# A change to a kernel

A Trainium2 kernel in raw Bass. Each change is traced through the code before it is run; then its result is given, and at the end why.

## The inputs

From the reference program:

~~~python
D_MODEL = 1024
BATCH = 1
SEQ = 128
DEPTH = 4
DEC_BATCH = 1
DEC_SEQ = 256
PAST_LEN = 128
GRID_W = 64
N_MIXERS = 4
N_LAYERS_POOL = (DEPTH + 3) // 4
N_LAYERS_SSD = (DEPTH + 2) // 4
N_LAYERS_CONV = (DEPTH + 1) // 4
N_LAYERS_ATTN = DEPTH // 4
N_MOD = 6
EPS = 1e-6
POOL_WINDOWS = (2, 4, 8, 16)
POOL_GROUP = D_MODEL // len(POOL_WINDOWS)
SSD_D_INNER = 2 * D_MODEL
SSD_HEAD_DIM = 64
SSD_HEADS = SSD_D_INNER // SSD_HEAD_DIM
SSD_GROUPS = 8
SSD_STATE = 128
SSD_CONV = 3
SSD_CHUNK = 128
SSD_GN = SSD_GROUPS * SSD_STATE
SSD_CONV_DIM = SSD_D_INNER + 2 * SSD_GN
SSD_IN_DIM = SSD_D_INNER + SSD_CONV_DIM + 2 * SSD_HEADS
CONF_KERNEL = 31
ATTN_HEADS = 8
ATTN_KV_HEADS = 2
ATTN_HEAD_DIM = 128
ROPE_THETA = 10000.0
Q_BLOCK = 128
FFN_DIM = 2816
FFN_CONV = 3
kernel_name = 'hybrid_diffusion_prefix_trunk_step'
~~~

The reference program's inputs, by name, type and shape:

~~~text
x_prompt: float32 [1, 128, 1024]
x_sample: float32 [1, 256, 1024]
state_ssd: float32 [1, 1, 2, 32, 64, 128]
cache_k: float32 [1, 1, 128, 2, 128]
cache_v: float32 [1, 1, 128, 2, 128]
c: float32 [1, 1024]
c_ctx: float32 [1024]
w_mod: float32 [4, 1024, 6144]
b_mod: float32 [4, 6144]
norm_g: float32 [4, 4, 1024]
pool_w: float32 [1, 4, 256, 256]
pool_scale: float32 [1, 1024]
ssd_w_in: float32 [1, 1024, 6208]
ssd_conv_w: float32 [1, 3, 4096]
ssd_conv_b: float32 [1, 4096]
ssd_dt_bias: float32 [1, 2, 32]
ssd_a_log: float32 [1, 2, 32]
ssd_d: float32 [1, 2, 32]
ssd_norm_g: float32 [1, 2048]
ssd_w_out: float32 [1, 2048, 1024]
conf_w_in: float32 [1, 1024, 2048]
conf_b_in: float32 [1, 2048]
conf_dw: float32 [1, 31, 1024]
conf_dw_b: float32 [1, 1024]
conf_ln_g: float32 [1, 1024]
conf_ln_b: float32 [1, 1024]
conf_w_out: float32 [1, 1024, 1024]
conf_b_out: float32 [1, 1024]
attn_w_qkv: float32 [1, 1024, 1536]
attn_q_g: float32 [1, 128]
attn_k_g: float32 [1, 128]
attn_w_o: float32 [1, 1024, 1024]
ffn_w_in: float32 [4, 1024, 5632]
ffn_dw: float32 [4, 3, 5632]
ffn_dw_b: float32 [4, 5632]
ffn_w_out: float32 [4, 2816, 1024]
~~~

## The kernel

This version passes the check below. Parts that the changes do not touch are left out, as marked.

~~~python
from contextlib import ExitStack
import numpy as np
import concourse.bass as bass
from concourse import mybir
F32 = mybir.dt.float32
F32R = mybir.dt.float32r
BF16 = mybir.dt.bfloat16
ALU = mybir.AluOpType
ACT = mybir.ActivationFunctionType
AX = mybir.AxisListType
P = 128
D = 1024
KD = D // P
# ... lines 14 to 27 left out
INNER = 2048
SSD_HEADS, HEAD = 32, 64
GROUPS, STATE = 8, 128
HPG = SSD_HEADS // GROUPS
GW = HPG * HEAD
KI = INNER // P
CONV_TILES = KI + 2 * GROUPS
# ... lines 35 to 41 stand in the diff
CGAP_AT = [REACH, 2 * REACH + 1 + CTX]
CONVOLVED = CGAP - TAPS31 + 1
CONV_DVE = 3
CONV_PE = KD - CONV_DVE
# ... lines 46 to 57 left out
C_DWB, C_LNG, C_LNB, C_ALL = (C_BIN + k * KD for k in (2, 3, 4, 5))
AH, AKV, AD = 8, 2, 128
REP = AH // AKV
PAST = 128
# ... lines 62 to 66 left out
A_COS, A_SIN, A_PERM, A_G, A_V, A_ALL = 0, LAT, 2 * LAT, 2 * LAT + AD, 2 * LAT + AD + 2, 2 * LAT + AD + 2 + AKV * AD
SLOTS = 4
# ... lines 69 to 99 left out
        s.n0, s.conv0 = n, conv
# ... lines 101 to 114 left out
    slot, uses, before, last, count = [], [], [], {}, {}
# ... lines 116 to 124 left out
def build_trunk(nc, a, out):
    lin, order, owner, dve_at = plan()
    phases, mod_slot, mod_uses, mod_before = mod_plan()
    chunks = len(owner)
    with ExitStack() as ctx:
        def sb(name, shape, dt=F32, stack=ctx):
            return stack.enter_context(nc.sbuf_tensor(name, shape, dt))
        def sem(name):
            return ctx.enter_context(nc.semaphore(name))
# ... lines 134 to 137 left out
        stage = sb("stage", [P, 2, KD, P])
        raw = sb("raw", [P, SLOTS, WIDE])
        w_hi = sb("w_hi", [P, SLOTS, WIDE], F32R)
        w_lo = sb("w_lo", [P, SLOTS, WIDE], F32R)
# ... lines 142 to 147 stand in the diff
        tri = sb("tri", [P, 2, P])
        modc = sb("modc", [P, 2, 6, 2, KD])
        coef = sb("coef", [P, 2, 4, 2, KD])
        gains = sb("gains", [P, DEPTH, 4, KD])
# ... lines 152 to 184 left out
        with ExitStack() as part:
            mod_y = []
            for i, count in enumerate((2, 3, 2)):
                with ExitStack() as under:
                    m = sb(f"mod_y{i}", [P, count, 2 * D], F32, under)
                mod_y += [(m, k) for k in range(count)]
                sb(f"mod_y_under{i}", [P, KI, COLS], F32, part)
        with ExitStack() as part:
            zt = sb("zt", [P, KI, COLS], F32, part)
# ... lines 194 to 202 stand in the diff
            y_lo = sb("y_lo", [P, KI, COLS], F32R, part)
        with ExitStack() as part:
            conf_tab = sb("conf_tab", [P, C_ALL], F32, part)
            linear_half = sb("linear_half", [P, HALF_SLOTS, COLS], F32, part)
# ... lines 207 to 230 left out
        g_hi, g_lo = g[:, :, 0, :], g[:, :, 1, :]
        flat_mod = mod_raw[:, :, :].rearrange("p s n -> p (s n)")
        flat_gb = gb[:, :, :].rearrange("p s n -> p (s n)")
        flat_wk = wk[:, :, :].rearrange("p s n -> p (s n)")
# ... lines 235 to 250 stand in the diff
        ln_sq = flat_wk[:, 0:4 * CONVOLVED].rearrange("p (s n) -> p s n", s=4)
        ln_std = flat_stage[:, 0:CONVOLVED]
        ln_inv = flat_stage[:, 512:512 + CONVOLVED]
        pair = [ctx.enter_context(nc.psum_tensor(f"pair{i}", [P, 1024], F32)) for i in range(4)]
        def bank(i):
            return pair[i // 2][:, i % 2 * 512:(i % 2 + 1) * 512]
# ... lines 257 to 270 left out
        w_loaded = [sem(f"w_loaded{i}") for i in range(SLOTS)]
# ... lines 272 to 314 left out
        z_dt = sem("z_dt")
        dt_pe = sem("dt_pe")
        dt_act = sem("dt_act")
        xbc_ready = sem("xbc_ready")
        s_turned = sem("s_turned")
        s_copied = sem("s_copied")
# ... lines 321 to 330 stand in the diff
        s_taken = sem("s_taken")
        s_y = sem("s_y")
        s_out = sem("s_out")
        state_loaded = [sem(f"state_loaded{i}") for i in range(2)]
# ... lines 335 to 408 left out
        def steps():
            for g in range(GROUPS):
                for c in range(3):
                    yield g, c, 3 * g + c, 2 * g + c - 1
# ... lines 413 to 418 stand in the diff
            return [(0, 1), (0,), (1,)][c]
        def units():
            for h in range(AH):
                for c in range(3):
# ... lines 423 to 442 left out
        class Chain:
            def __init__(self, engine, semaphore):
                self.engine, self.sem, self.n = engine, semaphore, 0
            def did(self, ins):
                ins.then_inc(self.sem, 1)
                self.n += 1
                return self.n
            def wait(self, n=None):
                self.engine.wait_ge(self.sem, self.n if n is None else n)
        @block.sync
        def _(sp):
# ... lines 454 to 460 left out
            def load_to(n):
                while done[0] < n:
                    m = done[0]
                    s = owner[m]
                    if m >= SLOTS:
                        sp.wait_ge(w_low_pool, m - SLOTS + 1)
                        sp.wait_ge(w_low_dve, dve_at[m - SLOTS])
                    sp.dma_start(raw[:, m % SLOTS, 0:s.width], a[s.name][m - s.n0]).then_inc(w_loaded[m % SLOTS], 16)
                    done[0] += 1
            def load_gate(t):
# ... lines 471 to 473 left out
                sp.dma_start(gb[:, :, :].rearrange("p s n -> p (s n)"),
                             rows_dram[2 + t:3 + t, :].broadcast_to([P, 2 * D])).then_inc(gb_loaded, 16)
# ... lines 476 to 482 left out
            sp.dma_start(rowc[:, :], a["pool_scale"].broadcast_to([P, D])).then_inc(loaded0, 16)
# ... lines 484 to 489 left out
            for r in range(2):
                sp.wait_ge(row_stored[r], 16)
                sp.dma_start(row0[:, r, :, :].rearrange("p s n -> p (s n)"),
                             rows_dram[r:r + 1, :].broadcast_to([P, 2 * D])).then_inc(row0_loaded, 16)
# ... lines 494 to 611 left out
        def _(pool):
            done = [0]
            def low_to(n):
                while done[0] < min(n, chunks):
                    m = done[0]
                    w = low_split(owner[m])
                    pool.wait_ge(w_rounded, m + 1)
                    pool.tensor_tensor(w_lo[:, m % SLOTS, 0:w], raw[:, m % SLOTS, 0:w],
                                       w_hi[:, m % SLOTS, 0:w].bitcast(F32), ALU.subtract).then_inc(w_low_pool, 1)
                    done[0] += 1
            def unit_low(t, c):
                e, cols = event(t, c), slice(AT[c], AT[c] + P)
                pool.wait_ge(h_hi_ready, e + 1)
                pool.tensor_tensor(h_lo[:, 0:4, cols], stage[:, e % 2, 0:4, :], h_hi[:, 0:4, cols].bitcast(F32),
                                   ALU.subtract).then_inc(h_lo_pool, 1)
# ... lines 627 to 633 left out
            pool.memset(ident[:, :], 0.0).then_inc(consts, 1)
# ... lines 635 to 638 left out
            pool.memset(tri[:, :, :], 1.0).then_inc(tri_init, 1)
            pool.memset(ones[:, :], 1.0).then_inc(consts, 1)
            pool.wait_ge(consts, 4)
            pool.wait_ge(tri_init, 1)
            for d in range(2):
                sign = -1 if d else 1
                pool.affine_select(out=tri[:, d, :], in_=tri[:, d, :], compare_op=ALU.is_ge, fill=0.0, base=0,
                                   pattern=[[sign, P]], channel_multiplier=-sign).then_inc(consts, 1)
# ... lines 647 to 653 stand in the diff
                        h0 = d * SSD_HEADS + g * HPG
                        ins = pool.tensor_tensor(x_end[:, d, :].rearrange("p (h q) -> p h q", h=HPG), xt,
# ... lines 656 to 668 stand in the diff
                            cs = c_scaled[v % 2][:, d, :].rearrange("p (h i) -> p h i", h=HPG)
                            c0 = AT[c]
                            pool.tensor_tensor(cs, cs, xbc[:, KI + GROUPS + g, c0:c0 + P].unsqueeze(1).broadcast_to(
                                [P, HPG, P]), ALU.mult).then_inc(s_cs, 1)
# ... lines 673 to 679 stand in the diff
                        pool.tensor_tensor(ssd_sum, ssd_sq[:, 0, :], ssd_sq[:, 1, :], ALU.add).then_inc(y_sq_added, 1)
# ... lines 681 to 686 stand in the diff
                pool.wait_ge(mod_used, end_pieces(3)[-1] + 1)
                end = 0
                for k, (_, w, _) in enumerate(STREAMS):
                    pool.memset(glu[:, :, end:CGAP_AT[k]], 0.0)
# ... lines 691 to 699 left out
            def rope_pool():
                n0 = lin["qk"].n0
                pool.wait_ge(attn_loaded, 32)
                for i, t in enumerate(QK_ORDER):
                    low_to(n0 + i + 5)
                    pool.wait_ge(qk_normed, i + 1)
                    to = q_turned[:, t, :] if t < AH else k_all[:, t - AH, PAST:]
                    pool.tensor_tensor(to, qkv[:, t, LAT0:LAT0 + LAT], attn_tab[:, A_COS:A_COS + LAT],
                                       ALU.mult).then_inc(qk_cos, 1)
            low_to(lin["pool"].n0 + 2)
            transition(0, lin["ffn_in0"].n0)
# ... lines 711 to 717 stand in the diff
                if l == 2:
                    conf_pool()
                    low_to(lin["conf_out"].n0 + KD)
                    transition(4, lin["ffn_in2"].n0)
                if l == 3:
                    rope_pool()
                    low_to(lin["attn_out"].n0 + KD)
# ... lines 725 to 729 left out
        def _(act):
            done = [0]
            def round_to(n):
                while done[0] < min(n, chunks):
                    m = done[0]
                    w = owner[m].width
                    act.wait_ge(w_loaded[m % SLOTS], 16 * (m // SLOTS + 1))
                    if m >= SLOTS:
                        act.wait_ge(w_used, m - SLOTS + 1)
                    act.activation(w_hi[:, m % SLOTS, 0:w], raw[:, m % SLOTS, 0:w], ACT.Copy).then_inc(w_rounded, 1)
                    done[0] += 1
            def root(i):
                act.wait_ge(ssq_ready, i + 1)
                act.activation(std[:, i:i + 1], ssq[:, i:i + 1], ACT.Sqrt, scale=1.0 / D,
                               bias=eps_col[:, 0:1]).then_inc(std_ready, 1)
# ... lines 745 to 765 left out
            def unit_stage(t, c):
# ... lines 767 to 774 left out
                for k in range(4):
                    ins = act.activation(stage[:, e % 2, k, :], pair[3][:, k * P:(k + 1) * P], ACT.Identity,
                                         scale=coef[:, l % 2, part, s, k:k + 1],
                                         bias=modc[:, l % 2, SHIFT1 if part else SHIFT0, s, k:k + 1])
                ins.then_inc(stage_act, 1)
            def unit_high(t, c):
# ... lines 781 to 783 left out
                act.activation(h_hi[:, :, cols], stage[:, e % 2, :, :], ACT.Copy).then_inc(h_hi_ready, 1)
# ... lines 785 to 800 left out
            def copy_row(r):
# ... lines 802 to 804 left out
                act.activation(grow[:, r % 2, :], ROW_BANK[0:16, 0:P], ACT.Copy).then_inc(row_copied, 1)
# ... lines 806 to 808 left out
            def ffn_in(l):
                s = lin[f"ffn_in{l}"]
                p0 = l * PAIRS
                for j in range(FFN_TILES):
                    c, pr = s.conv0 + j, j // 2
                    if j % 2 == 0 and j:
                        act.wait_ge(gate_ready, p0 + pr)
                        act.activation(g_hi[:, pr - 1, :], gate[:, (pr - 1) % 2, :], ACT.Copy).then_inc(g_hi_ready, 1)
                    act.wait_ge(w_used, s.n0 + j + 1)
                    act.activation(acc[:, j % 4, :], tile_bank(j)[:, 0:COLS], ACT.Identity, scale=taps[:, l, j, 1:2],
                                   bias=taps[:, l, j, 3:4]).then_inc(acc_ready, 1)
# ... lines 820 to 826 left out
                act.activation(g_hi[:, PAIRS - 1, :], gate[:, (PAIRS - 1) % 2, :], ACT.Copy).then_inc(g_hi_ready, 1)
            def ssd_conv():
                s = lin["ssd_conv"]
                for j in range(CONV_TILES):
                    act.wait_ge(w_used, s.n0 + j + 1)
                    act.activation(xbc[:, j, :], tile_bank(j)[:, 0:COLS], ACT.Identity, scale=ssd_taps[:, j, 1:2],
                                   bias=ssd_taps[:, j, 3:4]).then_inc(acc_ready, 1)
# ... lines 834 to 846 left out
            def dt_prepare():
                act.activation(rowc[:, 960:1024], dt_rows[:, 1, :], ACT.Exp).then_inc(dt_act, 1)
                act.wait_ge(w_used, lin["ssd_dt"].n0 + 1)
                act.activation(dt_columns, bank(7)[0:NDT, 0:COLS], ACT.Copy).then_inc(evac, 1)
                round_to(lin["ssd_dt"].n0 + 5)
                z_evac(0)
                act.wait_ge(z_dt, 3)
# ... lines 854 to 891 stand in the diff
                    act.wait_ge(yz_ready, m + 1)
                    if m >= 4:
                        act.wait_ge(y_sq_added, m - 4 if m > 4 else 1)
# ... lines 895 to 901 stand in the diff
            def conf_mix():
                s = lin["conf_in"]
                act.wait_ge(conf_loaded, 16)
                def conv_evac(k):
                    m = CONV_DVE + k
                    act.wait_ge(pe_tap, k + 1)
                    act.activation(convolved[:, m, :], bank(4 + k % 2)[:, 0:CONVOLVED], ACT.Identity,
                                   bias=conf_tab[:, C_DWB + m:C_DWB + m + 1]).then_inc(pe_conv, 1)
# ... lines 910 to 938 left out
                act.activation(ln_std, bank(7)[:, 0:CONVOLVED], ACT.Sqrt, scale=1.0 / D,
                               bias=eps_col[:, 0:1]).then_inc(ln_std_ready, 1)
                for m in range(KD + 1):
                    if m < KD:
                        act.wait_ge(ln_scaled, m + 1)
                        act.activation(convolved[:, m, :], convolved[:, m, :], ACT.Silu,
                                       scale=conf_tab[:, C_LNG + m:C_LNG + m + 1],
                                       bias=conf_tab[:, C_LNB + m:C_LNB + m + 1]).then_inc(mid_ready, 1)
# ... lines 947 to 952 left out
            def qk_mix():
                s = lin["qk"]
                for i in range(QK + 1):
# ... lines 956 to 965 left out
                    if i:
# ... lines 967 to 969 left out
                        act.activation(qk_std[:, (i - 1) % 2, :], bank(6 + (i - 1) % 2)[:, 0:COLS], ACT.Sqrt, scale=1.0 / AD,
                                       bias=eps_col[:, 0:1]).then_inc(qk_std_ready, 1)
# ... lines 972 to 979 left out
            def attn_act():
                for u in range(3 * AH + 3):
                    if u < 3 * AH:
# ... lines 983 to 987 left out
                        act.activation(prob[:, u % 2, 0:w], bank(u % 2)[:, 0:w], ACT.Exp, scale=SCALE,
                                       bias=neg_max[:, u % 2:u % 2 + 1], accum_out=row_sum[:, u % 2:u % 2 + 1]
# ... lines 990 to 1051 left out
        def _(vec):
            ch = Chain(vec, dve)
            done = [0]
            units_made = [0]
            def low_to(n):
                while done[0] < min(n, chunks):
                    m = done[0]
                    s = owner[m]
                    w0, w1 = low_split(s), s.width
                    if w0 < w1:
                        vec.wait_ge(w_rounded, m + 1)
                        vec.tensor_tensor(w_lo[:, m % SLOTS, w0:w1], raw[:, m % SLOTS, w0:w1],
                                          w_hi[:, m % SLOTS, w0:w1].bitcast(F32), ALU.subtract).then_inc(w_low_dve, 1)
                    done[0] += 1
# ... lines 1066 to 1100 left out
            def weigh(t, c):
                e, s = event(t, c), STREAM[c]
                to = wk[:, e % 2, :]
# ... lines 1104 to 1168 left out
            def ffn_in(l):
                s = lin[f"ffn_in{l}"]
                p0 = l * PAIRS
                for j in range(FFN_TILES):
# ... lines 1173 to 1175 left out
                    vec.scalar_tensor_tensor(out=acc[:, j % 4, 1:COLS], in0=b[:, 0:COLS - 1], scalar=taps[:, l, j, 0:1],
                                             in1=acc[:, j % 4, 1:COLS], op0=ALU.mult, op1=ALU.add).then_inc(tap_first, 1)
                    if j % 2 == 0 and j:
                        vec.wait_ge(g_hi_ready, p0 + pr)
                        vec.tensor_tensor(g_lo[:, pr - 1, :], gate[:, (pr - 1) % 2, :], g_hi[:, pr - 1, :].bitcast(F32),
                                          ALU.subtract).then_inc(g_lo_ready, 1)
                    vec.wait_ge(tap_first, c + 1)
                    vec.scalar_tensor_tensor(out=acc[:, j % 4, 0:COLS - 1], in0=b[:, 1:COLS], scalar=taps[:, l, j, 2:3],
                                             in1=acc[:, j % 4, 0:COLS - 1], op0=ALU.mult, op1=ALU.add).then_inc(conv_done, 1)
# ... lines 1185 to 1191 left out
                vec.tensor_tensor(g_lo[:, PAIRS - 1, :], gate[:, (PAIRS - 1) % 2, :], g_hi[:, PAIRS - 1, :].bitcast(F32),
                                  ALU.subtract).then_inc(g_lo_ready, 1)
            def ssd_conv():
                s = lin["ssd_conv"]
                for j in range(CONV_TILES):
# ... lines 1197 to 1199 left out
                    vec.scalar_tensor_tensor(out=xbc[:, j, 1:COLS], in0=b[:, 0:COLS - 1], scalar=ssd_taps[:, j, 0:1],
                                             in1=xbc[:, j, 1:COLS], op0=ALU.mult, op1=ALU.add).then_inc(tap_first, 1)
                    vec.wait_ge(tap_first, c + 1)
                    vec.scalar_tensor_tensor(out=xbc[:, j, 0:COLS - 1], in0=b[:, 1:COLS], scalar=ssd_taps[:, j, 2:3],
                                             in1=xbc[:, j, 0:COLS - 1], op0=ALU.mult, op1=ALU.add).then_inc(conv_done, 1)
                    low_to(s.n0 + j + 5)
                low_to(lin["ssd_z"].n0 + 4)
            def dt_prepare():
                n = [0]
                def link(ins):
                    n[0] += 1
                    ins.then_inc(z_dt, 1)
                    vec.wait_ge(z_dt, n[0])
                r, v, mag, e, q = (rowc[:, j * 192:(j + 1) * 192] for j in range(5))
                v3 = v.rearrange("p (c h) -> p c h", c=3)
                vec.wait_ge(dt_pe, 1)
# ... lines 1216 to 1219 left out
                vec.wait_ge(dt_act, 2)
                link(vec.tensor_scalar(r, e, 2.0, None, ALU.add))
                link(vec.reciprocal(r, r))
                link(vec.tensor_tensor(r, r, e, ALU.mult))
                link(vec.tensor_tensor(mag, r, r, ALU.mult))
                link(vec.tensor_scalar(q, mag, 1.0 / 15, None, ALU.mult))
                for k in (13, 11, 9, 7, 5, 3):
                    link(vec.scalar_tensor_tensor(out=q, in0=q, scalar=1.0 / k, in1=mag, op0=ALU.add, op1=ALU.mult))
                link(vec.scalar_tensor_tensor(out=q, in0=q, scalar=1.0, in1=r, op0=ALU.add, op1=ALU.mult))
# ... lines 1229 to 1249 stand in the diff
                ch.did(vec.tensor_tensor(skip, skip, ssd_cols[:, 1, :], ALU.add))
                ch.wait()
                def output(g, c, u):
                    vec.wait_ge(s_y, u + 1)
                    c0 = AT[c]
                    for t in range(2):
                        k = 2 * g + t
                        ins = vec.scalar_tensor_tensor(
                            out=xbc[:, k, c0:c0 + P], in0=xbc[:, k, c0:c0 + P], scalar=skip[:, k:k + 1],
                            in1=bank(4 + u % 2)[:, t * P:(t + 1) * P], op0=ALU.mult, op1=ALU.add)
                        if t:
                            ins.then_inc(s_out, 1)
                        else:
                            ch.did(ins)
                def take_state(g, c, u):
                    vec.wait_ge(s_state, u + 1)
                    if c == 0:
                        if g:
                            vec.wait_ge(state_stored, 16 * g)
                        vec.tensor_copy(state_new, bank(6).rearrange("p (d n) -> p d n", d=2)).then_inc(s_taken, 1)
                        return
                    d = c - 1
                    h0 = d * SSD_HEADS + g * HPG
                    if c == 1:
                        vec.wait_ge(state_loaded[g % 2], 16 * (g // 2 + 1))
                    if g:
                        vec.wait_ge(s_y, 3 * g)
                    n = ch.did(vec.tensor_tensor(
                        state1[:, d, :].rearrange("p (h q) -> p h q", h=HPG),
                        state0[:, g % 2, d, :].rearrange("p (h q) -> p h q", h=HPG),
                        full_decay[:, c, h0:h0 + HPG].unsqueeze(2).broadcast_to([P, HPG, HEAD]), ALU.mult))
                    ch.wait(n)
# ... lines 1282 to 1314 stand in the diff
                for step in ALL_STEPS[-SCAN_LAG:]:
                    output(*step[:3])
            def ssd_end():
                n0 = lin["ssd_out"].n0
                vec.wait_ge(s_out, 3 * GROUPS)
                vec.wait_ge(s_y, 3 * GROUPS)
                def y_low(m):
                    vec.wait_ge(y_hi_ready, m + 1)
                    vec.scalar_tensor_tensor(out=y_lo[:, m, :], in0=xbc[:, m, :], scalar=ssd_cols[:, 2, m:m + 1],
                                             in1=y_hi[:, m, :].bitcast(F32), op0=ALU.mult, op1=ALU.subtract
                                             ).then_inc(y_lo_ready, 1)
                for m in range(KI):
# ... lines 1327 to 1334 stand in the diff
                vec.wait_ge(conf_loaded, 16)
                ch.did(vec.tensor_tensor(ident4[:, :], ident[:, 0:LANES], ident[:, LANES:2 * LANES], ALU.add))
                for q in range(2, QUARTER):
                    ch.wait()
                    ch.did(vec.tensor_tensor(ident4[:, :], ident4[:, :], ident[:, q * LANES:(q + 1) * LANES], ALU.add))
                ch.wait()
# ... lines 1341 to 1348 left out
                for group in CONV_GROUPS:
                    size = len(group)
                    base = group[0] * TAPS31
                    for m in group:
                        vec.wait_ge(glu_ready, 1 + 2 * m + 2)
                        vec.tensor_scalar(convolved[:, m, :], glu[:, m, 0:CONVOLVED], conf_tab[:, m * TAPS31:m * TAPS31 + 1],
                                          conf_tab[:, C_DWB + m:C_DWB + m + 1], ALU.mult, ALU.add).then_inc(conf_tap, 1)
                    for k in range(1, TAPS31):
                        for m in group:
                            vec.wait_ge(conf_tap, base + size * (k - 1) + m - group[0] + 1)
                            vec.scalar_tensor_tensor(
                                out=convolved[:, m, :], in0=glu[:, m, k:k + CONVOLVED],
                                scalar=conf_tab[:, m * TAPS31 + k:m * TAPS31 + k + 1],
                                in1=convolved[:, m, :], op0=ALU.mult, op1=ALU.add).then_inc(conf_tap, 1)
                vec.wait_ge(ln_sum, 1)
                for m in range(KD):
                    vec.scalar_tensor_tensor(out=convolved[:, m, :], in0=bank(6)[:, 0:CONVOLVED], scalar=-1.0 / D,
                                             in1=convolved[:, m, :], op0=ALU.mult, op1=ALU.add).then_inc(ln_centred, 1)
# ... lines 1367 to 1383 left out
            def qk_mix():
                n0 = lin["qk"].n0
                vec.wait_ge(attn_loaded, 32)
                def rotate(i):
# ... lines 1388 to 1393 left out
                    to = q_turned[:, t, :] if t < AH else k_all[:, t - AH, PAST:]
                    vec.wait_ge(qk_cos, i + 1)
                    vec.wait_ge(qk_sin, i + 1)
                    vec.tensor_tensor(to, to, rot_sin[:, i % 2, :], ALU.add).then_inc(qk_turned, 1)
# ... lines 1398 to 1497 left out
        def _(ten):
# ... lines 1499 to 1501 left out
            def mod_piece(p):
# ... lines 1503 to 1507 left out
                to = mod_bank(i)
                for k in range(2):
                    for q in range(4):
                        ins = ten.matmul(to[32 * q:32 * q + 32, :], cond32[:, 2 * j + k, :], w[:, k, :, q, :],
                                         start=j == 0 and k == 0, stop=j == MOD_PIECES - 1 and k == 1,
                                         skip_group_check=True)
# ... lines 1514 to 1558 left out
            def out_part(hi, lo, k, n, c, first, last):
                cols = slice(AT[c], AT[c] + P)
                for half in range(2):
                    to = bank(2 * c + half)
# ... lines 1563 to 1611 left out
            def z_tiles(first, last):
                z = lin["ssd_z"]
                for m in range(first, last):
# ... lines 1615 to 1619 left out
                    tile(z_bank(m)[:, 0:COLS], z.n0 + m, P, slice(0, COLS)).then_inc(w_used, 1)
            def dt_prepare():
                dt = lin["ssd_dt"]
                chunk_ready(dt.n0)
                tile(bank(7)[0:NDT, 0:COLS], dt.n0, NDT, slice(0, COLS)).then_inc(w_used, 1)
                z_tiles(0, 1)
                ten.wait_ge(evac, EVAC_DT + 1)
                for c in range(3):
                    ins = ten.transpose(bank(6)[:, c * NDT:(c + 1) * NDT], dt_columns[:, AT[c]:AT[c] + P],
# ... lines 1629 to 1676 stand in the diff
                        ten.wait_ge(s_copied, u - 1)
                    b = bank(u % 2)
                    cols = slice(c0, c0 + P)
                    ten.transpose(b[:, 0:P], xbc[:, KI + g, cols], ident[:, :])
                    for t in range(2):
                        ten.transpose(b[:, (t + 1) * P:(t + 2) * P], xbc[:, 2 * g + t, cols], ident[:, :])
                    ten.matmul(b[:, 3 * P:], xbc[:, KI + g, cols], xbc[:, KI + GROUPS + g, cols],
                               start=True, stop=True).then_inc(s_turned, 1)
# ... lines 1685 to 1703 stand in the diff
                for j in range(CONV_TILES):
                    if j >= 4:
                        ten.wait_ge(conv_done, conv.conv0 + j - 3)
                    in_tile(conv, j, 1)
# ... lines 1708 to 1710 left out
                def ready(k):
                    ten.wait_ge(y_lo_ready, k + 1)
                    if k == KI - TAIL:
                        ten.wait_ge(y_sq_added, KI - 1)
                        for c in range(3):
                            ins = ten.matmul(bank(6)[:, c:c + 1], ssd_sum[:, AT[c]:AT[c] + P], ones[:, 0:1], start=True,
                                             stop=True, skip_group_check=True)
                        ins.then_inc(y_sum, 1)
# ... lines 1719 to 1725 stand in the diff
                in_start(3)
                def conv(k):
                    if k >= 2:
                        ten.wait_ge(pe_conv, k - 1)
# ... lines 1730 to 1769 left out
            def attn():
# ... lines 1771 to 1831 left out
                def values(h, c, u):
# ... lines 1833 to 1836 left out
                    if c:
                        rows = [attn_tab[:, A_V + kv.start:A_V + kv.stop], v_rows[:, 1, kv], v_rows[:, 2, kv]]
                    else:
                        rows = [v_rows[:, 0, kv]]
# ... lines 1841 to 1859 left out
            def pool_mix():
# ... lines 1861 to 1870 left out
                for k in range(KD):
# ... lines 1872 to 1874 left out
                    ten.matmul(bank(6 + k % 2)[:, 0:LAT0], h_rows[:, 0, ks], pool_m[:, g, 0:LAT0], start=True, stop=True,
                               skip_group_check=True)
# ... lines 1877 to 1886 left out
                for c in range(3):
# ... lines 1888 to 1892 left out
                    for g in range(4):
                        to = pair[c][:, g * 256:(g + 1) * 256]
# ... lines 1895 to 1943 left out
def lay_out(i):
# ... lines 1945 to 1968 left out
    halves = [t for p in range(KD) for t in (p, KD + p)]
# ... lines 1970 to 2016 left out
~~~

## The check

Each version is built for the chip and then run in the instruction-level simulator with its race detector on. The run must end, and the outputs must be finite and agree with the reference within bounds. A version can fail by a data race, a semaphore race, a deadlock, NaN or inf, wrong values, a read of memory that it has not written, or a refusal by the build. The simulator fills memory that was never written with NaN and refuses most reads of bytes that still belong to an earlier tile.

## Change 1, to the kernel above

~~~diff
--- before.py
+++ after.py
@@ -35,7 +35,10 @@
 NDT = 2 * SSD_HEADS
 SCAN_LAG = 2
 SCAN_SLOTS = SCAN_LAG + 1
-DT_DVE = 20
+DT_ADT = 18
+DT_DVE = DT_ADT + 2
+FAR = 2.0 ** 100
+DT_LEAST = 1e-37
 TAPS31 = 31
 REACH = TAPS31 // 2
 CGAP = REACH + CTX + REACH + 1 + LAT + REACH
@@ -142,6 +145,9 @@
         mod_raw = sb("mod_raw", [P, 2, 2 * D])
         gb = sb("gb", [P, 2, D])
         rowc = sb("rowc", [P, D])
+        with ExitStack() as part:
+            cum_rows = sb("cum_rows", [P, 3, P], F32R, part)
+            head_row = sb("head_row", [P, NDT], F32R, part)
         junk = sb("junk", [P, D], BF16)
         ident = sb("ident", [P, P])
         ones = sb("ones", [P, P])
@@ -194,9 +200,9 @@
             xbc = sb("xbc", [P, CONV_TILES, COLS], F32, part)
             state0 = sb("state0", [P, 2, 2, GW], F32, part)
             dtv = sb("dtv", [P, 3, NDT], F32, part)
-            adt = sb("adt", [P, 3, NDT], F32, part)
-            neg_cum = sb("neg_cum", [P, 3, NDT], F32, part)
-            back_cum = sb("back_cum", [P, 3, SSD_HEADS], F32, part)
+            shift = sb("shift", [P, 3, NDT], F32, part)
+            ident_r = sb("ident_r", [P, P], F32R, part)
+            outside = sb("outside", [P, 2, P], F32R, part)
         with ExitStack() as part:
             y_hi = sb("y_hi", [P, KI, COLS], F32R, part)
             sb("y_between", [P, KI, COLS], F32, part)
@@ -235,16 +241,17 @@
         flat_stage = stage[:, :, :, :].rearrange("p s k n -> p (s k n)")
         def by_dir(ap):
             return ap.rearrange("p (d n) -> p d n", d=2)
-        decay = [by_dir(flat_mod[:, k * 1024:(k + 1) * 1024]) for k in range(SCAN_SLOTS)]
+        decay = [flat_mod[:, k * 512:(k + 1) * 512] for k in range(SCAN_SLOTS)]
+        decay_back = [flat_mod[:, 1536 + k * 512:2048 + k * 512] for k in range(2)]
         c_scaled = [by_dir(flat_mod[:, 3072:4096]), by_dir(flat_gb[:, 1024:2048])]
-        turned = flat_gb[:, 0:1024].rearrange("p (u n) -> p u n", u=2)
-        x_dt = [by_dir(flat_wk[:, k * 512:(k + 1) * 512]) for k in range(SCAN_SLOTS)]
+        turned = [flat_gb[:, 0:512], flat_gb[:, 512:1024], flat_wk[:, 0:512]]
+        adt = flat_wk[:, 512:704].rearrange("p (c h) -> p c h", c=3)
+        log_dt = flat_wk[:, 704:896]
         x_end = by_dir(flat_wk[:, 1536:2048])
         state_new = by_dir(flat_stage[:, 0:512])
         to_end = flat_stage[:, 512:704].rearrange("p (c h) -> p c h", c=3)
         full_decay = flat_stage[:, 704:896].rearrange("p (c h) -> p c h", c=3)
         state1 = by_dir(flat_stage[:, 896:1408])
-        cb_mask = by_dir(flat_stage[:, 1408:1664])
         dt_columns = flat_stage[0:NDT, 1408:1408 + COLS]
         ssd_sq = flat_wk[:, 0:4 * COLS].rearrange("p (s n) -> p s n", s=4)
         ssd_sum = flat_stage[:, 0:COLS]
@@ -321,10 +328,10 @@
         s_cum = sem("s_cum")
         s_cexp = sem("s_cexp")
         s_seg = sem("s_seg")
-        s_seg_back = sem("s_seg_back")
+        s_sum = sem("s_sum")
+        s_rows = sem("s_rows")
         s_exp = sem("s_exp")
         s_w = sem("s_w")
-        s_xdt = sem("s_xdt")
         s_xend = sem("s_xend")
         s_cs = sem("s_cs")
         s_state = sem("s_state")
@@ -413,6 +420,8 @@
         ALL_STEPS = list(steps())
         def z_bank(m):
             return bank((2, 3, 7)[m % 3])
+        def seg_bank(u, d):
+            return bank((2, 3, 7)[(2 * u + d) % 3])
         def latent_step(v):
             return 3 * (v // 2) + 1 + v % 2
         def state_dirs(c):
@@ -647,7 +656,7 @@
             def scan_pool():
                 for g, c, u, v in steps():
                     pool.wait_ge(s_copied, u + 1)
-                    xt = turned[:, u % 2, P:P + GW].rearrange("p (h q) -> p h q", h=HPG)
+                    xt = turned[u % SCAN_SLOTS][:, P:P + GW].rearrange("p (h q) -> p h q", h=HPG)
                     if u:
                         pool.wait_ge(s_state, u)
                     for d in state_dirs(c):
@@ -656,13 +665,6 @@
                                                  to_end[:, c, h0:h0 + HPG].unsqueeze(2).broadcast_to([P, HPG, HEAD]),
                                                  ALU.mult)
                     ins.then_inc(s_xend, 1)
-                    if u >= SCAN_SLOTS:
-                        pool.wait_ge(s_y, u - SCAN_SLOTS + 1)
-                    for d in range(2):
-                        h0 = d * SSD_HEADS + g * HPG
-                        pool.tensor_tensor(x_dt[u % SCAN_SLOTS][:, d, :].rearrange("p (h q) -> p h q", h=HPG), xt,
-                                           dtv[:, c, h0:h0 + HPG].unsqueeze(2).broadcast_to([P, HPG, HEAD]),
-                                           ALU.mult).then_inc(s_xdt, 1)
                     if c:
                         for d in range(2):
                             pool.wait_ge(s_cexp, 2 * v + d + 1)
@@ -673,7 +675,7 @@
             def ssd_end():
                 n0 = lin["ssd_out"].n0
                 for m in range(KI):
-                    low_to(n0 + min(m + 3, KI))
+                    low_to(n0 + SLOTS + max(0, m - 6) // 2)
                     pool.wait_ge(y_sq_ready, m + 1)
                     if m == 1:
                         pool.wait_ge(state_stored, 16 * GROUPS)
@@ -681,6 +683,7 @@
                     elif m:
                         pool.wait_ge(y_sq_added, m - 1)
                         pool.tensor_tensor(ssd_sum, ssd_sum, ssd_sq[:, m % 4, :], ALU.add).then_inc(y_sq_added, 1)
+                low_to(n0 + KI)
             def conf_pool():
                 n0 = lin["conf_in"].n0
                 wait_out(pool, 3, 2)
@@ -711,7 +714,7 @@
             for l in range(DEPTH):
                 if l == 1:
                     low_to(lin["ssd_out"].n0 + SLOTS)
-                    pool.wait_ge(z_dt, DT_DVE)
+                    pool.wait_ge(dt_act, 5)
                     scan_pool()
                     ssd_end()
                     transition(2, lin["ffn_in1"].n0)
@@ -854,38 +857,34 @@
                 act.activation(rowc[:, 576:768], rowc[:, 384:576], ACT.Exp, scale=-1.0).then_inc(dt_act, 1)
                 for m in range(1, KI):
                     z_evac(m)
-                act.wait_ge(z_dt, DT_DVE - 1)
-                act.activation(to_end, to_end, ACT.Exp).then_inc(dt_act, 1)
-                act.activation(full_decay, full_decay, ACT.Exp).then_inc(dt_act, 1)
+                    if m == 3:
+                        act.wait_ge(z_dt, DT_ADT + 1)
+                        act.activation(log_dt, log_dt, ACT.Ln).then_inc(dt_act, 1)
+                    if m == 6:
+                        act.wait_ge(z_dt, DT_DVE)
+                        act.activation(to_end, to_end, ACT.Exp).then_inc(dt_act, 1)
+                        act.activation(full_decay, full_decay, ACT.Exp).then_inc(dt_act, 1)
+                        act.wait_ge(dt_pe, 3)
+                        act.activation(cum_rows[:, :, :], bank(4)[:, 0:3 * P].rearrange("p (c i) -> p c i", c=3),
+                                       ACT.Copy).then_inc(dt_act, 1)
             def scan_act():
                 for g, c, u, v in steps():
-                    act.wait_ge(s_turned, u + 1)
-                    if u >= 2:
-                        act.wait_ge(s_state, u - 1)
-                        act.wait_ge(s_xdt, 2 * (u - 1))
-                        act.wait_ge(s_w, 2 * (u - 2) + 2)
-                    act.activation(turned[:, u % 2, :], bank(u % 2), ACT.Copy).then_inc(s_copied, 1)
                     if c:
                         if v >= 2:
                             act.wait_ge(s_y, latent_step(v - 2) + 1)
                         for d in range(2):
                             act.wait_ge(s_cum, 2 * u + d + 1)
-                            act.activation(c_scaled[v % 2][:, d, :], bank(2 + d), ACT.Exp).then_inc(s_cexp, 1)
-                    if u >= SCAN_SLOTS:
-                        act.wait_ge(s_y, u - SCAN_SLOTS + 1)
-                    act.wait_ge(s_cum, 2 * u + 2)
-                    for h in range(HPG):
-                        hs = slice(h * P, (h + 1) * P)
-                        ins = act.activation(decay[u % SCAN_SLOTS][:, 1, hs], bank(3)[:, hs], ACT.Relu, scale=-1.0,
-                                             bias=back_cum[:, c, g * HPG + h:g * HPG + h + 1])
-                    ins.then_inc(s_seg_back, 1)
+                            act.activation(c_scaled[v % 2][:, d, :], seg_bank(u, d), ACT.Exp).then_inc(s_cexp, 1)
                     for d in range(2):
-                        if d:
-                            act.wait_ge(s_seg_back, u + 1)
-                        else:
-                            act.wait_ge(s_seg, u + 1)
-                        w = decay[u % SCAN_SLOTS][:, d, :]
-                        act.activation(w, w, ACT.Exp, scale=-1.0 if d else 1.0).then_inc(s_exp, 1)
+                        act.wait_ge(s_seg, 2 * u + d + 1)
+                        if d and u >= 2:
+                            act.wait_ge(s_sum, u - 1)
+                        to = decay_back[u % 2] if d else seg_bank(u, 0)
+                        for h in range(HPG):
+                            hs = slice(h * P, (h + 1) * P)
+                            col = d * SSD_HEADS + g * HPG + h
+                            ins = act.activation(to[:, hs], seg_bank(u, d)[:, hs], ACT.Exp, bias=shift[:, c, col:col + 1])
+                        ins.then_inc(s_exp, 1)
             def ssd_end():
                 n0 = lin["ssd_out"].n0
                 for m in range(KI):
@@ -895,7 +894,8 @@
                     act.activation(ssd_sq[:, m % 4, :], xbc[:, m, :], ACT.Square).then_inc(y_sq_ready, 1)
                     act.activation(y_hi[:, m, :], xbc[:, m, :], ACT.Identity, scale=ssd_cols[:, 2, m:m + 1]
                                    ).then_inc(y_hi_ready, 1)
-                    round_to(n0 + min(m + 3, KI))
+                    round_to(n0 + SLOTS + max(0, m - 6) // 2)
+                round_to(n0 + KI)
                 act.wait_ge(y_sum, 1)
                 act.activation(ssd_std[:, :], bank(6)[:, 0:3], ACT.Sqrt, scale=1.0 / INNER,
                                bias=eps_col[:, 0:1]).then_inc(ssd_std_ready, 1)
@@ -1229,21 +1229,32 @@
                 link(vec.tensor_scalar(v, v, 0.0, None, ALU.max))
                 flat_dt = dtv[:, :, :].rearrange("p c h -> p (c h)")
                 link(vec.scalar_tensor_tensor(out=flat_dt, in0=q, scalar=2.0, in1=v, op0=ALU.mult, op1=ALU.add))
-                link(vec.scalar_tensor_tensor(out=adt[:, :, :], in0=rowc[:, 960:1024].unsqueeze(1).broadcast_to([P, 3, NDT]),
+                link(vec.scalar_tensor_tensor(out=adt, in0=rowc[:, 960:1024].unsqueeze(1).broadcast_to([P, 3, NDT]),
                                               scalar=-1.0, in1=dtv[:, :, :], op0=ALU.mult, op1=ALU.mult))
-                assert n[0] == DT_DVE - 2
+                assert n[0] == DT_ADT
+                link(vec.tensor_scalar(log_dt, flat_dt, DT_LEAST, None, ALU.max))
+                halves = ident[:, :].rearrange("p (d r h) -> p d r h", d=2, r=2)
+                ch.did(vec.tensor_tensor(head_row[:, :].rearrange("p (d h) -> p d h", d=2), halves[:, :, 0, :],
+                                         halves[:, :, 1, :], ALU.add))
+                ch.did(vec.tensor_copy(ident_r[:, :], ident[:, :]))
+                ch.did(vec.tensor_scalar(outside[:, :, :], tri[:, :, :], 1.0, FAR, ALU.subtract, ALU.mult))
                 low_to(lin["ssd_z"].n0 + 6)
                 vec.wait_ge(dt_pe, 2)
                 cum = bank(5)[:, 0:192].rearrange("p (c h) -> p c h", c=3)
                 total = bank(5)[:, 192:384].rearrange("p (c h) -> p c h", c=3)
-                ch.did(vec.tensor_scalar(neg_cum[:, :, :], cum, -1.0, None, ALU.mult))
+                vec.wait_ge(dt_act, 3)
                 ch.did(vec.tensor_copy(full_decay, total))
-                ch.did(vec.tensor_copy(back_cum[:, :, :], cum[:, :, SSD_HEADS:]))
+                ch.did(vec.scalar_tensor_tensor(out=shift[:, :, :], in0=cum, scalar=-1.0,
+                                                in1=log_dt.rearrange("p (c h) -> p c h", c=3), op0=ALU.mult, op1=ALU.add))
                 ch.wait()
-                link(vec.tensor_tensor(to_end, full_decay, neg_cum[:, :, :], ALU.add))
+                link(vec.tensor_tensor(to_end, full_decay, shift[:, :, :], ALU.add))
+                low_to(lin["ssd_z"].n0 + 10)
+                vec.wait_ge(dt_act, 6)
+                for d in range(2):
+                    low_rows = slice((2 * d + 1) * SSD_HEADS, (2 * d + 2) * SSD_HEADS)
+                    vec.tensor_tensor(cum_rows[low_rows, :, :], bank(4)[low_rows, 0:3 * P].rearrange("p (c i) -> p c i", c=3),
+                                      cum_rows[low_rows, :, :].bitcast(F32), ALU.subtract).then_inc(s_rows, 1)
                 low_to(lin["ssd_out"].n0 + SLOTS)
-                vec.wait_ge(dt_act, 4)
-                link(vec.tensor_tensor(to_end, to_end, dtv[:, :, :], ALU.mult))
                 assert n[0] == DT_DVE
             def scan_dve():
                 skip = ssd_cols[:, 0, :]
@@ -1282,33 +1293,20 @@
                     vec.tensor_tensor(state1[:, d, :], state1[:, d, :], bank(6)[:, d * GW:(d + 1) * GW],
                                       ALU.add).then_inc(s_taken, 1)
                 for g, c, u, v in steps():
+                    vec.wait_ge(s_turned, u + 1)
+                    if u >= SCAN_SLOTS:
+                        vec.wait_ge(s_y, u - SCAN_SLOTS + 1)
+                    vec.tensor_copy(turned[u % SCAN_SLOTS], bank(u % 2)).then_inc(s_copied, 1)
                     if u:
                         take_state(*ALL_STEPS[u - 1][:3])
+                    vec.wait_ge(s_exp, 2 * u + 2)
+                    vec.tensor_tensor(seg_bank(u, 0), seg_bank(u, 0), decay_back[u % 2], ALU.add).then_inc(s_sum, 1)
+                    vec.wait_ge(s_sum, u + 1)
                     vec.wait_ge(s_copied, u + 1)
-                    if u:
-                        vec.wait_ge(s_w, 2 * u)
-                    for d in range(2):
-                        ch.did(vec.tensor_tensor(cb_mask[:, d, :], turned[:, u % 2, P + GW:], tri[:, d, :], ALU.mult))
-                    masks = ch.n
-                    if u >= SCAN_SLOTS:
-                        vec.wait_ge(s_y, u - SCAN_SLOTS + 1)
-                    vec.wait_ge(s_cum, 2 * u + 1)
-                    if c:
-                        vec.wait_ge(s_cexp, 2 * v + 1)
-                    for h in range(HPG):
-                        col = g * HPG + h
-                        ins = vec.tensor_scalar(decay[u % SCAN_SLOTS][:, 0, h * P:(h + 1) * P], bank(2)[:, h * P:(h + 1) * P],
-                                                neg_cum[:, c, col:col + 1], 0.0, ALU.add, ALU.min)
-                        if h == HPG - 1:
-                            ins.then_inc(s_seg, 1)
-                        else:
-                            ch.did(ins)
-                    ch.wait(masks)
-                    for d in range(2):
-                        vec.wait_ge(s_exp, 2 * u + d + 1)
-                        w = decay[u % SCAN_SLOTS][:, d, :].rearrange("p (h i) -> p h i", h=HPG)
-                        vec.tensor_tensor(w, w, cb_mask[:, d, :].unsqueeze(1).broadcast_to([P, HPG, P]),
-                                          ALU.mult).then_inc(s_w, 1)
+                    vec.tensor_tensor(decay[u % SCAN_SLOTS].rearrange("p (h i) -> p h i", h=HPG),
+                                      seg_bank(u, 0).rearrange("p (h i) -> p h i", h=HPG),
+                                      turned[u % SCAN_SLOTS][:, P + GW:].unsqueeze(1).broadcast_to([P, HPG, P]),
+                                      ALU.mult).then_inc(s_w, 1)
                     if u >= SCAN_LAG:
                         output(*ALL_STEPS[u - SCAN_LAG][:3])
                 take_state(*ALL_STEPS[-1][:3])
@@ -1327,8 +1325,9 @@
                     vec.tensor_tensor(xbc[:, m, :], xbc[:, m, :], zt[:, m, :], ALU.mult).then_inc(yz_ready, 1)
                     if m:
                         y_low(m - 1)
-                    low_to(n0 + min(m + 3, KI))
+                    low_to(n0 + SLOTS + max(0, m - 6) // 2)
                 y_low(KI - 1)
+                low_to(n0 + KI)
                 vec.wait_ge(ssd_std_ready, 1)
                 vec.reciprocal(ssd_inv[:, :], ssd_std[:, :]).then_inc(ssd_inv_ready, 1)
             def conf_mix():
@@ -1629,48 +1628,60 @@
                                         ident[0:NDT, 0:NDT])
                 ins.then_inc(dt_pe, 1)
                 z_tiles(1, 4)
-                ten.wait_ge(z_dt, DT_DVE - 2)
+                ten.wait_ge(z_dt, DT_ADT)
                 cum = bank(5)[:, 0:192].rearrange("p (c h) -> p c h", c=3)
                 for d in range(2):
                     hs = slice(d * SSD_HEADS, (d + 1) * SSD_HEADS)
                     ten.matmul(cum[:, :, hs], tri[:, d, :], adt[:, :, hs], start=True, stop=True, skip_group_check=True)
-                ten.matmul(bank(5)[:, 192:384], ones[:, :], adt[:, :, :].rearrange("p c h -> p (c h)"),
+                ten.matmul(bank(5)[:, 192:384], ones[:, :], adt.rearrange("p c h -> p (c h)"),
                            start=True, stop=True, skip_group_check=True).then_inc(dt_pe, 1)
+                for c in range(3):
+                    for d in range(2):
+                        hs = slice(d * SSD_HEADS, (d + 1) * SSD_HEADS)
+                        for rows in range(2 * d, 2 * d + 2):
+                            ins = ten.matmul(bank(4)[rows * SSD_HEADS:(rows + 1) * SSD_HEADS, c * P:(c + 1) * P],
+                                             adt[:, c, hs], tri[:, d, :], start=True, stop=True, skip_group_check=True)
+                ins.then_inc(dt_pe, 1)
                 z_tiles(4, KI)
                 ten.wait_ge(evac, EVAC_Z + KI)
             def scan_pe():
-                def output(g, c, u, v):
-                    if u >= 2:
-                        ten.wait_ge(s_out, u - 1)
-                    ten.wait_ge(s_w, 2 * u + 2)
-                    ten.wait_ge(s_xdt, 2 * u + 2)
-                    if c:
-                        ten.wait_ge(s_cs, 2 * v + 2)
-                        ten.wait_ge(s_taken, 3 * g + 3)
-                        ten.wait_ge(state_loaded[g % 2], 16 * (g // 2 + 1))
+                def output(g, c, u, v, heads):
+                    if heads[0] == 0:
+                        if u >= 2:
+                            ten.wait_ge(s_out, u - 1)
+                        ten.wait_ge(s_w, u + 1)
+                        ten.wait_ge(s_copied, u + 1)
+                        if c:
+                            ten.wait_ge(s_cs, 2 * v + 2)
+                            ten.wait_ge(s_taken, 3 * g + 3)
+                            ten.wait_ge(state_loaded[g % 2], 16 * (g // 2 + 1))
                     b = bank(4 + u % 2)
-                    for h in range(HPG):
+                    for h in heads:
                         o = b[HEAD * (h % 2):HEAD * (h % 2 + 1), h // 2 * P:(h // 2 + 1) * P]
                         hs, ws = slice(h * HEAD, (h + 1) * HEAD), slice(h * P, (h + 1) * P)
-                        terms = [(x_dt[u % SCAN_SLOTS][:, d, hs], decay[u % SCAN_SLOTS][:, d, ws]) for d in range(2)]
+                        terms = [(turned[u % SCAN_SLOTS][:, P + h * HEAD:P + (h + 1) * HEAD], decay[u % SCAN_SLOTS][:, ws])]
                         if c:
                             for d in range(2):
                                 st = state0[:, g % 2, d, hs] if d == c - 1 else state1[:, d, hs]
                                 terms.append((st, c_scaled[v % 2][:, d, ws]))
                         for n, (lhs, rhs) in enumerate(terms):
                             ins = ten.matmul(o, lhs, rhs, start=n == 0, stop=n == len(terms) - 1)
-                    ins.then_inc(s_y, 1)
+                    if heads[-1] == HPG - 1:
+                        ins.then_inc(s_y, 1)
+                def outside_of(u, d):
+                    ten.matmul(seg_bank(u, d), ident_r[:, :], outside[:, d, :].unsqueeze(1).broadcast_to([P, HPG, P]),
+                               start=False, stop=True, skip_group_check=True).then_inc(s_seg, 1)
                 def states(c, u):
                     ten.wait_ge(s_copied, u + 1)
                     ten.wait_ge(s_xend, u + 1)
                     if u:
                         ten.wait_ge(s_taken, u)
                     for d in state_dirs(c):
-                        ins = ten.matmul(bank(6)[:, d * GW:(d + 1) * GW], turned[:, u % 2, 0:P], x_end[:, d, :],
+                        ins = ten.matmul(bank(6)[:, d * GW:(d + 1) * GW], turned[u % SCAN_SLOTS][:, 0:P], x_end[:, d, :],
                                          start=True, stop=True, skip_group_check=True)
                     ins.then_inc(s_state, 1)
                 ten.wait_ge(xbc_ready, CONV_TILES)
-                ten.wait_ge(z_dt, DT_DVE)
+                ten.wait_ge(s_rows, 2)
                 for g, c, u, v in steps():
                     c0 = AT[c]
                     if u >= 2:
@@ -1685,19 +1696,25 @@
                     if u:
                         states((u - 1) % 3, u - 1)
                     for d in range(2):
-                        if u:
-                            ten.wait_ge((s_seg, s_seg_back)[d], u)
+                        i = 2 * u + d - 3
+                        if i >= 0:
+                            ten.wait_ge(s_exp if i % 2 else s_w, i + 1 if i % 2 else i // 2 + 1)
                         for h in range(HPG):
                             col = d * SSD_HEADS + g * HPG + h
-                            ins = ten.matmul(bank(2 + d)[:, h * P:(h + 1) * P],
-                                             adt[:, c, col:col + 1].broadcast_to([P, P]), tri[:, d, :],
-                                             start=True, stop=True, skip_group_check=True)
+                            ins = ten.matmul(seg_bank(u, d)[:, h * P:(h + 1) * P], head_row[:, col:col + 1].broadcast_to([P, P]),
+                                             cum_rows[:, c, :], start=True, stop=False, skip_group_check=True)
                         ins.then_inc(s_cum, 1)
-                    if u >= SCAN_LAG:
-                        output(*ALL_STEPS[u - SCAN_LAG])
+                        if not c:
+                            outside_of(u, d)
+                    for d in range(2):
+                        if u >= SCAN_LAG:
+                            output(*ALL_STEPS[u - SCAN_LAG], range(2 * d, 2 * d + 2))
+                        if c:
+                            ten.wait_ge(s_cexp, 2 * v + d + 1)
+                            outside_of(u, d)
                 states(2, 3 * GROUPS - 1)
                 for step in ALL_STEPS[-SCAN_LAG:]:
-                    output(*step)
+                    output(*step, range(HPG))
             def ssd():
                 conv = lin["ssd_conv"]
                 in_start(1)
@@ -1719,7 +1736,7 @@
                 def free(c):
                     ten.wait_ge(s_out, 3 * GROUPS)
                     ten.wait_ge(s_taken, 3 * GROUPS)
-                    ten.wait_ge(s_exp, 6 * GROUPS)
+                    ten.wait_ge(s_w, 3 * GROUPS)
                 out_product(sums, 2, y_hi, y_lo, ready, free)
             def conf():
                 s = lin["conf_in"]
~~~

### Trace

1. The hunks, in order.
- Constants: `DT_ADT = 18`, `DT_DVE = 20`, `FAR`, `DT_LEAST`.
- Buffers: `cum_rows` and `head_row` (F32R) are allocated before `junk` and released. `shift`, `ident_r` and `outside` replace `adt`, `neg_cum` and `back_cum`.
- Views: `decay` has three slots of 512, `decay_back` two, `turned` three. `adt` moves to `flat_wk` and `log_dt` is added there; `x_dt` and `cb_mask` go.
- Semaphores: `s_sum` and `s_rows` replace `s_seg_back` and `s_xdt`. `seg_bank` rotates banks 2, 3, 7.
- Pool: the `x_dt` products go, and `dt_act` 5 gates the scan. `ssd_end` prefetches differently on three engines.
- ACT: `Ln` of `log_dt`, the `cum_rows` copy, and exponentials with `shift` as bias.
- DVE: `head_row`, `ident_r`, `outside`, `shift`, low rows; in the scan the `turned` copy, a sum and one product.
- PE: row sums into bank 4, a `head_row` by `cum_rows` matmul per head, then `outside_of`; `output` in two halves; `free` waits on `s_w`.

2. Do the views fit? `cum_rows` takes 1536 bytes and `head_row` 256, so 1792, under the 2048 of `junk`. In `flat_mod`, `decay` covers 0 to 1536, `decay_back` 1536 to 2560, `c_scaled` 3072 to 4096. In `flat_wk`, `turned[2]` is 0 to 512, `adt` 512 to 704, `log_dt` 704 to 896, `x_end` 1536 to 2048. They are disjoint. The uses of `junk` are left out.

3. Do the preparation counts meet? The adt link is `z_dt` 18, the `log_dt` maximum 19, `to_end` 20. The two earlier ACT increments give `dt_act` 2, then `Ln` 3, `to_end` 4, `full_decay` 5, `cum_rows` 6. DVE waits for 3 before `shift` and for 6 before the low rows. Pool's 5 covers its read of `to_end`. PE reaches `dt_pe` 3 after `z_dt` 18 only, which ACT can await. The chunk pace inside `z_evac` is left out, so `low_to(lin["ssd_z"].n0 + 10)` cannot be fully counted; nothing printed closes a cycle.

4. Are the row sums correct? PE writes bank 4 at partitions 0, 32, 64, 96 with M = 32: rows 0-31 and 32-63 both hold direction 0, the next two blocks direction 1. ACT rounds all of it into `cum_rows`; DVE replaces rows 32-63 and 96-127 by the remainder. `head_row` adds ident columns of `r` 0 and 1, so column `d * 32 + h` selects partitions `64d + h` and `64d + 32 + h`, high plus remainder. PE waits for `s_rows` 2 before the scan, and that queue is preceded by the writes of `head_row`, `ident_r` and `outside`. `ch.wait()` after `shift` also covers them. This closes.

5. Are the new operands legal? `seg_bank(u, 0)` plus `decay_back` has one PSUM input and one SBUF input on DVE; so does the product with `turned`. The Trainium skill's PSUM page allows one PSUM tensor input and 4-byte writes. `outside[:, d, :]` broadcast to four blocks gives 512 columns, one bank, with both matmul operands F32R. Legal.

6. Is a seg bank reused too early? At u = 1, d = 0: i = -1, event 2, bank 7, no wait. At u = 1, d = 1: i = 0, event 3 reuses bank 2 of event 0; the wait is `s_w` 1, after DVE's last read. At u = 2, d = 0: i = 1, event 4 reuses bank 3; the wait is `s_exp` 2. At u = 23, d = 1: i = 44, `s_w` 23. Even events are released by DVE, odd by ACT. Closed.

7. Can the scan lock? At PE step u one wait is `s_w` u, DVE's step u-1. DVE there needs `s_turned` u and `s_exp` 2u, both from PE's step u-1, and `s_y` u-2 for the `turned` slot, from `output(u-3)` in PE's step u-1. That output needs, for c = 1, `s_taken` through step u-2. DVE takes that in step u-1, after `s_state` u-1 from PE's same step and before `s_exp`. The copy's wait at DVE step u-1 is `s_y` u-3, which is earlier. `s_cexp` waits on ACT, whose `s_y` refers three steps back. No cycle.

8. Is `decay_back` safe? ACT waits `s_sum` u-1 before slot u % 2, so step u-2's read is complete. `decay` slot u % 3 is rewritten after `s_y` u-2, reached through the copy's wait on the same DVE queue. Closed.

9. Does the mask accumulate onto the sums? Each head runs
`ten.matmul(seg_bank(u, d)[:, h * P:(h + 1) * P], ... start=True, stop=False`
and then one matmul over all 512 columns with `start=False`. Take u = 0, d = 0, bank 2. Head 0 clears the bank's written bits and sets columns 0-127. Head 1, also `start=True`, clears again and sets 128-255. Head 2 leaves 256-383, head 3 leaves only 384-511. The Trainium skill's PSUM page says a first_mm matmul clears the bits, not the data, over the whole 2 KiB bank on the quadrants written, and that a matmul without it overwrites where the bit is clear.

10. So `outside_of` adds only on columns 384-511. On 0-383 it overwrites the row sums with `outside`, which is 0 inside the triangle and -2^100 outside. `skip_group_check=True` silences a group check and does not alter the bits. No other write comes between. This holds for all 24 steps and both directions; for c > 0, `c_scaled` is read before the mask and remains right.

11. What follows in value? ACT should form exp(cum_i - cum_j + log dt_j). For heads 0, 1 and 2 of each group it forms exp(-cum_j + log dt_j) inside the triangle. adt is minus exp(A_log) times dt, so -cum_j is positive and grows over 128 positions. An average step above about 0.7 carries it past 88, where fp32 exp is inf. The old code kept this bounded with `ALU.min` against 0 and a `Relu`; the new code relies on the lost row sum. The drawn A_log and dt bias are left out, so whether the exponent crosses 88 is not fixed by the printed lines. With 64 head-directions and 128 positions, one crossing suffices, and inf then goes through `decay`, the output matmul and the norm, where inf over inf makes NaN.

12. Remaining places. `output` in halves finishes each head's group before the next begins, so its `start` flags harm nothing even with `outside_of` between, which uses another bank. In `ssd_end`, `n0 + SLOTS + max(0, m - 6) // 2` reaches n0 + 8 at m = 15, and the trailing calls finish to `n0 + KI`. ACT's `round_to(n0 + KI)` stands before the `y_sum` wait; the chunk order of `out_product` is left out. No fault is shown.

13. Weighing. The orders, slots and counts traced close. The certain fault on every schedule is the written bits cleared by heads 1 to 3 before the `start=False` mask matmul. Its effect is unbounded exponentials for three heads in four. Inf or NaN is forecast as the first symptom, with finite wrong values as the alternative if the decays are small.

Verdict before the run: it produces NaN or inf (chance of passing: 7 in 100).

### Result

The version produced NaN or inf.

~~~text
NonfiniteError: dt.float32@pair1_set+640:[[1024, 128], [1, 128]]_acted has 2775 nonfinite elements, 16.937255859375%
~~~

## Trying a fix

Steps 9 to 11 found this. `pair1_set+640` with 128 columns is bank 3, head 1, read by ACT's `Exp`. 2775 is 74 * 75 / 2: one triangle's shape, in which an uncancelled cumulative sum overflows 74 partitions, as when `outside_of` overwrites the row sums.

~~~diff
--- before.py
+++ after.py
@@ -1703,5 +1703,5 @@
                             col = d * SSD_HEADS + g * HPG + h
                             ins = ten.matmul(seg_bank(u, d)[:, h * P:(h + 1) * P], head_row[:, col:col + 1].broadcast_to([P, P]),
-                                             cum_rows[:, c, :], start=True, stop=False, skip_group_check=True)
+                                             cum_rows[:, c, :], start=h == 0, stop=False, skip_group_check=True)
                         ins.then_inc(s_cum, 1)
                         if not c:
~~~

Head 0 clears the bank's written bits; heads 1 to 3 find their columns clear, overwrite old data and set the bits. The 512-column mask matmul then adds everywhere, and each inside exponent is again a bounded decay plus the log of dt. No wait, count or buffer changes. `output` completes each group before the next, so its flags stay. The remaining risk is a later fault in left-out uses, such as `junk`, or rounding. Chance of passing: 85 in 100.

The patched version passed the check.

The run confirms that clearing once per bank removes the nonfinite values and that the outputs agree within bounds; the patched version was not run on a chip. The patch cures the fault and gives up no overlap and no part of the change. The flags in the scan's `output` need no like change, since each head's group ends before the next begins. The worry about `junk` rested on left-out lines, and no fault showed there.

## Why change 1 failed

The Trainium skill's PSUM page gives the deciding rule: a matmul with `start=True` clears the written bits, not the data, of its whole 2 KiB bank on the quadrants it writes, and a later one without the flag overwrites where the bit is clear.

Before the change nothing accumulated onto these sums. The mask was a product with `cb_mask`, so four clears did no harm. The page measured the bits on trn2, so a chip would also lose the sums, without an error.

The trace in hindsight. Steps 9 and 10 decided it, and step 11 carried it to overflow.

Step 7 is false in "`s_y` u-2 for the `turned` slot, from `output(u-3)`": the copy at DVE step u-1 waits for u-1 - 3 + 1 = u-3, from `output(u-4)`. The step's own later sentence has the right value, and no cycle results.

Step 11 counts too many places in "With 64 head-directions": that is every head in both directions, but step 10 spares head 3 of each group, so 48 are affected.

The size of the decays rested on left-out inputs. The result settles that some exponents cross the fp32 limit, already at the activation. The patched version's pass agrees with the orders and counts of steps 3, 6 and 8 in the simulator. No second fault showed.

To carry over. When a change adds one wide accumulating matmul over a bank filled by several narrower ones, check that no `start=True` after the first of them clears bits, in that bank and quadrants, on which the wide one relies. Then work out what each column holds where its bit was cleared.
